# A change to a kernel

A Trainium2 kernel in raw Bass. Each change is traced through the code before it is run; then its result is given, and at the end why.

## The inputs

From the reference program:

~~~python
D_MODEL = 1024
BATCH = 1
SEQ = 1024
DEPTH = 1
MEM_LEN = 256
NORM_EPS = 1e-6
MLA_HEADS = 8
MLA_NOPE_DIM = 64
MLA_ROPE_DIM = 32
MLA_QK_DIM = MLA_NOPE_DIM + MLA_ROPE_DIM
MLA_V_DIM = 64
MLA_Q_RANK = 192
MLA_KV_RANK = 128
ROPE_BASE = 10000.0
Q_BLOCK = 128
HG_HEADS = 4
HG_KEY_DIM = 128
HG_VAL_DIM = 128
HG_CHUNK = 64
MLA_WIDTH = MLA_HEADS * MLA_V_DIM
HG_FWIDTH = HG_HEADS * HG_KEY_DIM
HG_WIDTH = HG_HEADS * HG_VAL_DIM
MIX_WIDTH = MLA_WIDTH + HG_WIDTH
IN_SIZES = (MLA_Q_RANK, MLA_KV_RANK, MLA_ROPE_DIM, HG_FWIDTH, HG_FWIDTH, HG_FWIDTH, HG_WIDTH, HG_WIDTH)
IN_WIDTH = sum(IN_SIZES)
X_HEADS = 4
X_HEAD_DIM = D_MODEL // X_HEADS
MOE_GROUPS = 8
MOE_PER_GROUP = 8
MOE_EXPERTS = MOE_GROUPS * MOE_PER_GROUP
MOE_TOP_K = 2
MOE_HIDDEN = 256
MOE_BLOCK = 128
_first_inputs = first_inputs
SSM_GROUP = 16
SSM_WIDTH = D_MODEL // 2
SSM_GROUPS = SSM_WIDTH // SSM_GROUP
SSM_STATE = 64
CONV_WIDTH = D_MODEL
CONV_K = 3
D_FF = 4 * D_MODEL
DT_MIN = 1e-3
DT_MAX = 1e-1
def setup_inputs(seed=0):
    out = dict(first_inputs(seed))
    for name, value in second_inputs(seed + 1).items():
        if name != "x":
            out[name + "_2"] = value
    return out
def setup_inputs(seed=0):
    import zlib
    import numpy as np
    out = dict(_drawn_inputs(seed))
    spreads = {}
    factors = {'norm_ffn': 8.0,
     'moe_w_group': 3.831,
     'moe_b_group': 8.0,
     'moe_w_expert': 4.103,
     'moe_b_expert': 8.0,
     'moe_w_gate': 3.809,
     'moe_w_up': 3.583,
     'moe_w_down': 3.585,
     'norm_mix_g_2': 59.373,
     'b_in_2': 59.419,
     'lam_re_2': 64.0,
     'lam_im_2': 64.0,
     'log_dt_2': 64.0,
     'ssm_b_re_2': 64.0,
     'ssm_b_im_2': 64.0,
     'ssm_c_re_2': 64.0,
     'ssm_c_im_2': 64.0,
     'ssm_d_2': 200.0,
     'w_glu_a_2': 3.276,
     'w_glu_b_2': 23.905,
     'conv_b_2': 200.0,
     'norm_mlp_g_2': 200.0,
     'norm_final_g_2': 22.885}
    for name, (base, spread) in spreads.items():
        noise = np.random.default_rng([zlib.crc32(name.encode()), seed]).standard_normal(out[name].shape)
        drawn = base * np.exp(spread * noise) if base else spread * noise
        out[name] = jnp.asarray(drawn.astype(out[name].dtype))
    for name, factor in factors.items():
        out[name] = (out[name] * factor).astype(out[name].dtype)
    return out
~~~

## The kernel

This version passes the check below. Parts that the changes do not touch are left out, as marked.

~~~python
import math
from contextlib import ExitStack
import numpy as np
import concourse.bass as bass
from concourse import mybir
P = 128
F32 = mybir.dt.float32
F32R = mybir.dt.float32r
BF16 = mybir.dt.bfloat16
I32 = mybir.dt.int32
ALU = mybir.AluOpType
ACT = mybir.ActivationFunctionType
AX = mybir.AxisListType.X
T = 1024
NT = T // P
D = 1024
KD = D // P
EPS = 1e-6
CH = 512
# ... lines 20 to 22 left out
HALF = ROPE // 2
# ... lines 24 to 27 left out
MEM = 256
XH, XD = 4, 256
G, PG, E, EH = 8, 8, 64, 256
# ... lines 31 to 33 left out
NBLK = PAIRED + OVB
# ... lines 35 to 46 left out
    def __init__(self, eng, sem, tally):
        self.eng, self.sem, self.tally = eng, sem, tally
# ... lines 49 to 54 left out
        self.nc, self.ctx, self.n, self.live, self.spent, self.held = nc, ctx, 0, [], [], []
# ... lines 56 to 60 left out
    def chain(self, name, eng):
        sem, tally = self.own[name]
        return Chain(eng, sem, tally)
    def sem(self, name):
        self.n += 1
        self.live.append(self.nc.alloc_semaphore(f"{name}_{self.n}"))
        return self.live[-1]
    def hold_sem(self, name):
        self.held.append(self.nc.alloc_semaphore(name))
        return self.held[-1]
# ... lines 71 to 73 left out
    def recycle(self, most=60):
        if len(self.live) > most:
            self.spent += self.live
            self.live = []
# ... lines 78 to 84 left out
    def keep_busy(self, bank, n):
        for _ in range(n):
            self.nc.tensor.matmul(bank[:, 0:P], self.ident[:], self.ones[:], start=True, stop=True)
def sbuf(ctx, nc, name, shape, dt=F32):
    return ctx.enter_context(nc.sbuf_tensor(name, shape, dt))
def twins(ctx, nc, name, other, shape):
    tensor = sbuf(ctx, nc, name, shape)
    return tensor, nc.alloc_sbuf_tensor_at(other, shape, F32, offset=nc.sbuf_base - 4 * math.prod(shape[1:]))
# ... lines 93 to 96 left out
    rows = a["x"][0].rearrange("(m p) d -> p m d", p=P)
# ... lines 98 to 131 left out
def norm_transpose(c, name, src, dst, gain, tiles, keep=None):
# ... lines 133 to 135 left out
        junk = sbuf(ctx, nc, f"{name}_junk", [P, D])
        ssq = sbuf(ctx, nc, f"{name}_ssq", [P, tiles])
        rstd = sbuf(ctx, nc, f"{name}_rstd", [P, tiles])
        normed = sbuf(ctx, nc, f"{name}_normed", [P, 2, D])
        ps = psum(ctx, nc, f"{name}_ps", 4)
        squared, scale_ready, row_ready, turned, evacuated = [
            c.sem(f"{name}_{x}") for x in ("squared", "scale_ready", "row_ready", "turned", "evacuated")]
        kept = [c.sem(f"{name}_kept{b}") for b in range(2)]
# ... lines 144 to 189 left out
def norm_split(c, name, src, dst, gain, tiles, room=None, loads=(), arrived=None, fetch=None,
               gain_in=None, ahead=None, first=None, stream=None, following=None, sums_of=None):
# ... lines 192 to 195 left out
    tiles = len(blocks)
    rows = lambda n: blocks[n][0][:, blocks[n][1]]
    part = lambda n, i: blocks[n][2][i][:, :, blocks[n][1] * P:(blocks[n][1] + 1) * P]
    with ExitStack() as ctx:
        ssq = sbuf(ctx, nc, f"{name}_ssq", [P, tiles])
        rstd = sbuf(ctx, nc, f"{name}_rstd", [P, tiles])
        if room is None:
            room = sbuf(ctx, nc, f"{name}_room", [P, 3 * D])[:]
        junk, normed = room[:, 2 * D:3 * D], room[:, 0:2 * D].rearrange("p (b d) -> p b d", b=2)
        ps = psum(ctx, nc, f"{name}_ps", 8)
        summed, rooted, inverted, row_ready, turned, high_ready, evacuated = [c.sem(f"{name}_{x}") for x in (
            "summed", "rooted", "inverted", "row_ready", "turned", "high_ready", "evacuated")]
# ... lines 208 to 211 left out
        sums = lambda m: ps[:, 2 * (m % 4):2 * (m % 4) + 2, :].rearrange("p b (k t) -> p (b k) t", t=P)
# ... lines 213 to 313 left out
    def __init__(self, w, rows, src, evacuate, engine, tokens=None, then=None, finish=None, after=0,
                 ready=None, tiles=None, places=None):
        self.tiles, self.places = tiles, places
        self.w, self.rows, self.evacuate, self.engine, self.then = w, rows, evacuate, engine, then
        self.src, self.nk, self.finish, self.after, self.ready = src, w.shape[1], finish, after, ready
        self.tokens = tokens or (lambda b: slice(b * P, (b + 1) * P))
class Stream:
    def __init__(self, c, ctx, name, kp=2, cuts=2, at=None):
# ... lines 322 to 332 left out
    def begin(self, sp, jobs):
        for s, (_, _, w) in enumerate(self.pieces(jobs)[:2]):
            self.load(sp, s, w)
        self.started = 2
# ... lines 337 to 339 left out
        raw, (high, _) = self.first_pieces(self.pieces(jobs)[0][2])
# ... lines 341 to 343 left out
        raw, (high, low) = self.first_pieces(self.pieces(jobs)[0][2])
        dve.wait_ge(ready, 1)
        self.c.nc.vector.tensor_tensor(low.bitcast(F32R), raw, high, ALU.subtract).then_inc(done, 1)
def project(c, name, stream, jobs, banks=8, source=None, source_at=0, side=None, following=None, fetch=None, tail=None,
            busy=(0, 0)):
# ... lines 349 to 351 left out
    n, started, before, precut = len(pieces), stream.started, list(c.arrivals), stream.precut
    tiles = [list(j.tiles or range(banks)) for j in jobs]
    places = [list(j.places or range(banks)) for j in jobs]
    multiplied = [sum(len(tiles[i]) for i, _, _ in pieces[:s]) for s in range(n + 1)]
    stream.started = stream.precut = 0
# ... lines 357 to 360 left out
        ps = psum(ctx, nc, f"{name}_ps", banks if side and side.banks else 8)
# ... lines 362 to 367 left out
        high_ready, low_ready, products = [c.sem(f"{name}_{x}") for x in ("high_ready", "low_ready", "products")]
        next_high, next_low = c.sem(f"{name}_next_high"), c.sem(f"{name}_next_low")
        emptied = {e: c.sem(f"{name}_{e}_emptied") for e in ("scalar", "vector")}
# ... lines 371 to 380 left out
        def part(s, which):
            return stream.cut[:, s % cuts, which, :, :pieces[s][2].shape[-1]]
# ... lines 383 to 524 left out
        ps = psum(ctx, nc, f"{name}_ps", 8)
        turned, high_ready, emptied = [c.sem(f"{name}_{x}") for x in ("turned", "high_ready", "emptied")]
        sums = lambda n: ps[:, n % 8].rearrange("p (k t) -> p k t", t=P)
# ... lines 528 to 551 left out
        ps = psum(ctx, nc, f"{name}_ps", 8)
        turned = c.sem(f"{name}_turned")
        out = [c.sem(f"{name}_out{e}") for e in range(2)]
        def run(eng, copy, parity):
            for n in range(parity, len(items), 2):
                eng.wait_ge(turned, n + 1)
                evacuate(n, ps[:, n % 8], copy).then_inc(out[parity], 1)
# ... lines 559 to 588 left out
        bias = sbuf(ctx, nc, f"{name}_bias", [P, n])
        total = sbuf(ctx, nc, f"{name}_total", [P, n])
        inv = sbuf(ctx, nc, f"{name}_inv", [P, n])
        scored, bias_ready, probs_ready, turned, mixed, stored = [
            c.sem(f"{name}_{x}") for x in
            ("scored", "bias_ready", "probs_ready", "turned", "mixed", "stored")]
        copied = [c.sem(f"{name}_copied{s}") for s in range(nsb)]
# ... lines 596 to 695 left out
        top, bias, total, inv = [sbuf(ctx, nc, f"{name}_{x}", [P, n]) for x in ("top", "bias", "total", "inv")]
        scored, bias_ready, probs_ready, scaled, turned, mixed, stored = [
            c.sem(f"{name}_{x}") for x in
            ("scored", "bias_ready", "probs_ready", "scaled", "turned", "mixed", "stored")]
        copied = [c.sem(f"{name}_copied{s}") for s in range(nsb)]
# ... lines 701 to 707 left out
        def due(x):
            p, e = divmod(x, 4)
            heads = [0] if x < 0 else [1] if x == 0 else [2 * p + 2] if e == 1 else [2 * p + 3] if e == 3 else []
            return x + 1 if x + 1 < n // per else None, [h for h in heads if h < MH]
# ... lines 712 to 835 left out
    meaned, rooted = c.sem(f"{name}_meaned"), c.sem(f"{name}_rooted")
# ... lines 837 to 851 left out
def wide_norm(c, name, x, junk, ssq, width, gain, store=None):
    nc = c.nc
    c.recycle()
    tiles, groups = x.shape[1], x.shape[2]
    rooted, scaled = c.sem(f"{name}_rooted"), c.sem(f"{name}_scaled")
# ... lines 857 to 887 left out
    for part in (PI_A, PI_B, PI_C):
# ... lines 889 to 892 left out
    do = c.chain("gpsimd", pool)
# ... lines 894 to 900 left out
        do(nc.gpsimd.affine_select(out=blocks(now), in_=blocks(c.ones[:]), compare_op=ALU.is_ge, fill=0.0,
                                   base=0, pattern=[[-w, P // w], [0, w]], channel_multiplier=1))
        do(nc.gpsimd.affine_select(out=blocks(now), in_=blocks(now), compare_op=ALU.is_ge, fill=0.0,
                                   base=w - 1, pattern=[[w, P // w], [0, w]], channel_multiplier=-1))
# ... lines 905 to 916 left out
        whole, mine = lies("hg_whole", [P, 2, 2, T // 2], 48), lies("hg_mine", [P, 2, T], 56)
# ... lines 918 to 920 left out
        ps = psum(ctx, nc, "hg_ps", 8)
# ... lines 922 to 925 left out
        merged, turned, copied, update, stepped, summed, evacuated = [per_slot(n) for n in (
            "merged", "turned", "copied", "update", "stepped", "summed", "evacuated")]
# ... lines 928 to 1124 left out
    def vector(self, dve, s):
        pass
    def scalar(self, act, s):
        pass
# ... lines 1129 to 1134 left out
    def gpsimd(self, pool):
        pass
# ... lines 1137 to 1145 left out
    def sums(self, m):
        ps, b = (self.tail_ps, 2 * m) if m < NT // 2 else (self.ps, 4 + 2 * (m % 2))
        return ps[:, b:b + 2].rearrange("p b (k t) -> p (b k) t", t=P)
    def part(self, m, i):
        return self.dst[i][:, :, m * P:(m + 1) * P]
# ... lines 1151 to 1200 left out
    def scalar(self, act, s):
        for m in {1: (4, 5), 2: (6,), 3: (7,)}.get(s, ()):
            self.high(act, m)
    def vector(self, dve, s):
        for m, step in {0: ((4, "scale"), (5, "scale")), 1: ((4, "low"), (6, "scale"), (5, "low"), (7, "scale")),
                        2: ((6, "low"),), 3: ((7, "low"),)}.get(s, ()):
            self.scale(dve, m) if step == "scale" else self.low(dve, m)
# ... lines 1208 to 1233 left out
    def vector(self, dve, s):
        if self.dve is None:
            self.dve = self.vector_steps(dve)
        self.turn(self.dve, s, 2.5)
    def scalar(self, act, s):
        if self.act is None:
            self.act = self.scalar_steps(act)
        self.turn(self.act, s, 1.5)
# ... lines 1242 to 1554 left out
PRODUCTS = (("A11", "B11", 0, True), ("A12", "B21", 1, True), ("S2", "T2", 0, False), ("S4", "B22", 1, True),
            ("S1", "T1", 0, False), ("S3", "T3", 1, True), ("A22", "T4", 1, False))
TAKES = ((("11", True),), (("11", False),), (("21", True),), (("12", True),), (("12", False), ("22", True)),
# ... lines 1558 to 1560 left out
SUMS_AT = {1: SUMS[0:2], 2: SUMS[2:4], 3: SUMS[4:5], 4: SUMS[5:6], 6: SUMS[6:7], 7: SUMS[7:8]}
USES = {name: q for q, names in enumerate(PRODUCTS) for name in names[:2]}
FINAL = ("11", "12", "22", "21")
SLOTS = {"B11": (0, 1), "T1": (0, 2), "B21": (1, 1), "T2": (2, 3), "T4": (2, 4), "B22": (3, 1), "T3": (3, 2)}
# ... lines 1565 to 1573 stand in the diff
class Beside:
    def opened(self, ps):
        pass
    def fetch(self, sp):
# ... lines 1578 to 1586 left out
    def scalar(self, act, g):
        pass
    def scalar_end(self, act):
        pass
    def vector(self, dve, g):
        pass
# ... lines 1593 to 1600 left out
    def vector_end(self, dve):
        pass
    def opening(self, pe):
        pass
    def before(self, pe, g):
# ... lines 1606 to 1608 left out
    def tensor_end(self, pe):
        pass
class Sevens:
    def __init__(self, c, name, units, slots, sums, a_ring, w_ring, beside, started=1, keep=False):
        self.c, self.nc, self.units, self.name, self.beside, self.started = c, c.nc, units, name, beside, started
        self.slots, self.sums, self.a_ring, self.w_ring = slots, sums, a_ring, w_ring
        sem = lambda n: (c.hold_sem if keep else c.sem)(f"{name}_{n}")
# ... lines 1616 to 1618 left out
        self.summed, self.products, self.added, self.copied, self.made = [sem(n) for n in (
            "summed", "products", "added", "copied", "made")]
        self.adds, self.copies = [], []
        adds = copies = 0
        for u, unit in enumerate(units):
# ... lines 1624 to 1630 stand in the diff
        return g // 14, g % 14 // 2, g % 2
    def at(self, u, q):
        return 7 * u + q
    def split(self, u, name, h):
# ... lines 1635 to 1669 left out
    def act_ready(self, eng, u, name, h):
        made = self.units[u].made
# ... lines 1672 to 1675 left out
    def high_a(self, act, g):
# ... lines 1677 to 1687 left out
    def high_w(self, act, g):
# ... lines 1689 to 1695 left out
    def low_a(self, dve, g):
# ... lines 1697 to 1702 left out
    def low_w(self, dve, g):
        u, q, h = self.piece(g)
        dve.wait_ge(self.w_high, g + 1)
        self.nc.vector.tensor_tensor(self.w_part(g, 1).bitcast(F32R), self.w_slot(PRODUCTS[q][1], h),
                                     self.w_part(g, 0), ALU.subtract).then_inc(self.w_low, 1)
    def sum(self, dve, u, name, h):
        nc, out = self.nc, self.a_sum(name, h)
        if name == "S1":
            self.act_ready(dve, u, "A22", h)
            self.act_ready(dve, u, "A21", h)
            if u:
                dve.wait_ge(self.a_low, self.split(u - 1, "S1", h))
            ins = nc.vector.tensor_tensor(out, self.a_block(u, "A22", h), self.a_block(u, "A21", h), ALU.subtract)
        elif name == "S2":
            if u:
                dve.wait_ge(self.a_low, self.split(u - 1, "S3", h))
# ... lines 1719 to 1721 left out
        elif name == "S4":
            dve.wait_ge(self.a_low, self.split(u, "S2", h))
            ins = nc.vector.scalar_tensor_tensor(out, self.a_block(u, "A12", h), -1.0, self.a_sum("S2", h),
                                                 ALU.mult, ALU.subtract)
        else:
            dve.wait_ge(self.a_low, self.split(u, "S4", h))
# ... lines 1728 to 1739 stand in the diff
            if first and self.units[u].free:
                self.units[u].free(eng, block)
            if first and self.units[u].made == "rows" and block == "11":
                eng.wait_ge(self.beside.rows.turned, 6)
            for tile in range(4):
                ps, at = self.ps[:, 4 * PRODUCTS[q][2] + tile], self.c_block(u, block, tile)
                eng.wait_ge(self.products, 4 * g + tile + 1)
                if mine == "scalar":
                    if len(TAKES[q]) > 1:
                        eng.wait_ge(self.added, adds + tile + 1)
                    nc.scalar.activation(at, ps, ACT.Copy, scale=-1.0 if q in NEGATIVE else 1.0).then_inc(
                        self.copied, 1)
# ... lines 1752 to 1763 stand in the diff
                    self.added, 1)
    def close(self, eng, u, q):
        for block in [b for b, first in TAKES[q] if not first]:
            for h in range(2):
                eng.wait_ge(self.added, self.adds[self.at(u, q)] + 2 * h + 2)
                self.units[u].close[1](eng, block, h).then_inc(self.made, 1)
    def bank_free(self, pe, u, q, tile):
        if q in (0, 1):
            u, q = u - 1, (4, 6)[q]
        else:
# ... lines 1774 to 1780 stand in the diff
        if n:
            pe.wait_ge(self.added, self.adds[self.at(u, q)] + 4 * (n - 1) + tile + 1)
    def multiply(self, pe, g, tile):
        u, q, h = self.piece(g)
        _, _, banks, opens = PRODUCTS[q]
# ... lines 1786 to 1795 left out
    def begin(self, sp):
        for name, slot in (("B22", 2), ("B11", 0), ("B21", 1)) if self.started else (("B11", 0), ("B22", 2), ("B21", 1)):
            for h in range(2):
                self.load(sp, 0, name, slot, h)
    def first_sums(self, pool, u):
        for name, times in (("B11", 1), ("B12", 2)):
            for h in range(2):
                self.filled(pool, u, 2, h, times)
                self.load_more(pool, u, name, 2, h)
    def added_by(self, u, q, tile):
        return self.adds[self.at(u, q)] + tile + 1
    def run(self):
        c, nc, beside = self.c, self.nc, self.beside
        units, n = self.units, 14 * len(self.units)
        with ExitStack() as ctx:
            self.ps = psum(ctx, nc, f"{self.name}_ps", 8)
            beside.opened(self.ps)
            with nc.Block() as block:
# ... lines 1814 to 1828 left out
                def _(pool):
                    c.clear()
                    for u in range(len(units)):
                        if u or not self.started:
                            self.first_sums(pool, u)
                        for name, slot, was in (("B12", 0, "B11"), ("B21", 2, "T2"), ("B12", 3, "B22")):
                            for h in range(2):
                                pool.wait_ge(self.w_low, self.split(u, was, h))
# ... lines 1837 to 1839 left out
                def _(act):
# ... lines 1841 to 1846 left out
                    for g in range(n):
                        u, q, h = self.piece(g)
                        if g + 2 < n:
                            self.high_w(act, g + 2)
                            beside.between(act, g)
                            self.high_a(act, g + 2)
                        beside.scalar(act, g)
                        if g and h == 0:
# ... lines 1855 to 1861 stand in the diff
                def _(dve):
                    for g in range(self.started, 2):
                        if not self.started:
                            self.low_a(dve, g)
                        self.low_w(dve, g)
# ... lines 1867 to 1898 left out
def mix_first(c, a, x):
    nc = c.nc
    with ExitStack() as ctx:
        s = lambda n, shape, dt=F32: sbuf(ctx, nc, n, shape, dt)
        hT, high = twins(ctx, nc, "mix_hT", "mix_high", [P, KD, T])
# ... lines 1904 to 1913 left out
        lies = lambda n, shape, kb: nc.alloc_sbuf_tensor_at(n, shape, F32, offset=home + 1024 * kb)
        with ExitStack() as hg:
# ... lines 1916 to 1921 left out
            def s(n, shape, dt=F32):
                t = nc.alloc_sbuf_tensor_at(n, shape, dt, offset=behind[0])
                behind[0] += -(-4 * math.prod(shape[1:]) // 32) * 32
                return t
# ... lines 1926 to 1950 left out
            with low_:
                stream = Stream(c, low_, "mix_w", kp=1, cuts=3)
                low_.enter_context(nc.sbuf_tensor("mix_small", [P, (behind[0] - nc.sbuf_base) // 4], F32))
# ... lines 1954 to 2005 left out
    def __init__(self, c, a, x, back, kv_jobs):
        self.c, self.a, self.x, self.back, self.kv_jobs = c, a, x, back, kv_jobs
        self.turned = MemoryTurned(c, c.memory)
        self.next_high, self.next_low = c.sem("mix_out_next_high"), c.sem("mix_out_next_low")
# ... lines 2010 to 2027 left out
    def scalar(self, act, g):
        if g == 9:
            self.turned.scalar(act, 4)
        if g == 13:
            self.turned.beside_sums(act, None, None)
    def scalar_end(self, act):
        sv = self.sevens
        act.wait_ge(sv.w_low, sv.split(0, "T1", 1))
        self.c.memory.stream.first_high(act, self.kv_jobs, self.next_high)
# ... lines 2037 to 2041 left out
    def vector_end(self, dve):
        self.c.memory.stream.first_low(dve, self.kv_jobs, self.next_high, self.next_low)
        self.c.memory.stream.precut = 1
# ... lines 2045 to 2052 left out
    def tensor_end(self, pe):
        self.turned.first_split(pe)
        self.c.keep_busy(self.turned.tail_ps[:, 0], 8)
# ... lines 2056 to 2089 left out
class MemoryTurned(Side):
    def __init__(self, c, rows):
        self.c, self.nc, self.rows = c, c.nc, rows
        self.summed, self.rooted, self.inverted, self.row_ready, self.turned, self.high_ready, self.split = [
            c.sem(f"x_mem_{n}") for n in (
                "summed", "rooted", "inverted", "row_ready", "turned", "high_ready", "split")]
    def sums(self, m):
        return self.tail_ps[:, 2 * m:2 * m + 2].rearrange("p b (k t) -> p (b k) t", t=P)
    def part(self, m, i):
        return self.rows.memT[i][:, :, m * P:(m + 1) * P]
    def scalar(self, act, s):
# ... lines 2101 to 2104 left out
        for m in range(MEM // P):
            self.nc.scalar.activation(r.junk[:], r.mem[:, m], ACT.Square,
                                      accum_out=r.ssq[:, m:m + 1]).then_inc(self.summed, 1)
# ... lines 2108 to 2123 left out
    def turn(self, pe, m):
        pe.wait_ge(self.row_ready, m + 1)
# ... lines 2126 to 2129 left out
    def beside_sums(self, act, added, before):
        for m in range(MEM // P):
            act.wait_ge(self.turned, m + 1)
            self.nc.scalar.activation(self.part(m, 0).bitcast(F32R), self.sums(m), ACT.Copy).then_inc(
                self.high_ready, 1)
    def after_sum(self, dve, b):
        if b is None:
            for m in range(MEM // P):
                dve.wait_ge(self.high_ready, m + 1)
                self.nc.vector.tensor_tensor(self.part(m, 1).bitcast(F32R), self.sums(m), self.part(m, 0),
                                             ALU.subtract).then_inc(self.split, 1)
    def last_stores(self, sp):
# ... lines 2142 to 2174 stand in the diff
            dve.wait_ge(self.rooted, m + 1)
            nc.vector.reciprocal(self.rstd[:, m:m + 1], self.rstd[:, m:m + 1]).then_inc(self.inverted, 1)
            if m >= 2:
                dve.wait_ge(self.turned, m - 1)
# ... lines 2179 to 2213 stand in the diff
        do(nc.vector.tensor_tensor(self.gain, self.gain, self.other, ALU.mult))
        for m in range(MEM // P):
            do(nc.vector.tensor_tensor(self.squares, self.keys(m), self.keys(m), ALU.mult))
            yield 1.3
            nc.vector.tensor_reduce(self.ssq[:, m], self.squares, AX, ALU.add).then_inc(self.summed, 1)
            dve.wait_ge(self.summed, m + 1)
            yield 1.1
        dve.wait_ge(self.rooted, 1)
        do(nc.vector.reciprocal(self.ssq, self.ssq))
        for m in range(MEM // P):
# ... lines 2224 to 2249 stand in the diff
    n = XH * NT
    EARLY = {n - 10: (0, True), n - 8: (0, False), n - 6: (1, True), n - 4: (1, False)}
    place = lambda i: divmod(i, NT)
    probs, probsT = rows.probs, rows.probsT
    items = [("k", m, g) for m in range(nk) for g in range(2)] + [("q", m, g) for g in range(2) for m in range(NT)]
    with ExitStack() as ctx:
# ... lines 2256 to 2258 left out
        top, bias, total, inv = [sbuf(ctx, nc, f"{name}_{x}", [P, n]) for x in ("top", "bias", "total", "inv")]
# ... lines 2260 to 2264 left out
        mixed = [c.sem(f"{name}_mixed{d}") for d in range(2)]
        copied = [c.sem(f"{name}_copied{e}") for e in range(2)]
# ... lines 2267 to 2280 left out
        def copy_probs(eng, copy, i):
            eng.wait_ge(turned, i + 1)
            g, e = divmod(i, per)
            if g >= 2:
                eng.wait_ge(mixed[1], g - 1)
            copy(probsT[:, g % 2, :, e * P:(e + 1) * P],
                 ps_t[:, i % 2, :MEM].rearrange("p (j t) -> p j t", t=P)).then_inc(copied[i % 2], 1)
        def store(eng, copy, g, d):
            h, half = divmod(g * per, NT)
            eng.wait_ge(mixed[d], g + 1)
            copy(out[:, 2 * h + d, half * P:half * P + CH], ps_o[:, (2 * g + d) % 3]).then_inc(stored[d], 1)
        with nc.Block() as block:
# ... lines 2293 to 2298 stand in the diff
            @block.tensor
            def _(pe):
                for k, (what, m, g) in enumerate(items):
# ... lines 2302 to 2308 left out
                def scores(i):
                    h, m = place(i)
                    if i == 0:
                        for e in range(2):
                            pe.wait_ge(taken_in[e], len(items) // 2)
# ... lines 2314 to 2379 left out
            def _(act):
# ... lines 2381 to 2390 left out
                for i in range(n + per + 2):
# ... lines 2392 to 2397 left out
                    if i in EARLY:
# ... lines 2399 to 2401 left out
                        (following.high_w if w else following.high_a)(act, g)
def cross_first(c, a, x):
    nc = c.nc
    kv_cols = 2 * XH * XD
    rows, base = c.memory, nc.sbuf_base
    with ExitStack() as ctx:
# ... lines 2408 to 2417 stand in the diff
        gain, other = s("x_gain", [P, 2]), s("x_other", [P, 2])
        ssq, q_ssq = s("x_ssq", [P, MEM // P, XH]), s("x_q_ssq", [P, XH, NT])
        def job(src, dst, i, w, engine):
            copy = (lambda o, t: nc.scalar.activation(o, t, ACT.Copy)) if engine == "scalar" else (
# ... lines 2422 to 2428 stand in the diff
        def fetch(sp):
# ... lines 2430 to 2457 stand in the diff
        sv = self.sevens
        if g == 11:
            for m in range(NT // 2):
                act.wait_ge(sv.added, sv.added_by(0, 4, m))
                self.first_rows.root(act, m, sv.sums[1].rearrange("p a b -> p (a b)")[:, 0:D])
    def scalar_end(self, act):
        sv, rows = self.sevens, self.first_rows
        for m in range(NT // 2, rows.ROOTED):
            act.wait_ge(sv.added, sv.added_by(0, 6, m - NT // 2))
            rows.root(act, m, sv.sums[1].rearrange("p a b -> p (a b)")[:, 0:D])
# ... lines 2468 to 2471 left out
class FirstRows:
    ROOTED, SCALED = 6, 3
    def __init__(self, c, a, x, base):
# ... lines 2475 to 2505 left out
def router(c, a, x, gain, w1, w2, slot_tok, slot_row, oend, weights, xn, early, following):
    nc, ahead_rows = c.nc, c.first_rows
    c.recycle(0)
    NE = G + E
    down = 4 * 2 * (EH // P) * D
    over_weights = lambda name, shape, back: nc.alloc_sbuf_tensor_at(name, shape, F32, offset=nc.sbuf_base - back)
    hT = over_weights("ffn_hT", [P, KD, T], 3 * down + 4 * KD * T)
# ... lines 2513 to 2517 left out
    BUF = 7
# ... lines 2519 to 2935 left out
    def __init__(self, c, a, xn, y, gain, slot_tok, slot_row, weights, gathers, oend, ov_expert, ov_count):
        self.c, self.nc, self.oend, self.ov_expert, self.ov_count = c, c.nc, oend, ov_expert, ov_count
        self.make = lambda base, banks: ExpertSteps(
            c, None, "moe", a, xn, y, gain, slot_tok, slot_row, BUFS, 1, 2, 3, weights, gathers, None, base, banks)
    def begin(self, base, routed, banks):
        self.routed = routed
        self.steps = self.make(base, banks)
        self.numbered = self.c.sem("moe_over_blocks_numbered")
        return self
# ... lines 2945 to 3001 left out
def moe_first(c, a, x):
    nc = c.nc
    xn = nc.dram_tensor("ffn_rows", [T, D], F32).ap()
# ... lines 3005 to 3227 left out
    def vector(self, dve, s):
        if self.dve is None:
            self.dve = self.vector_steps(dve)
        self.turn(self.dve, s, 100.0)
    def scalar(self, act, s):
        if self.act is None:
            self.act = self.scalar_steps(act)
        self.turn(self.act, s, 100.0)
# ... lines 3236 to 3239 left out
    def sums(self, n):
        return self.ps[:, n % 4].rearrange("p (k t) -> p k t", t=P)
# ... lines 3242 to 3286 left out
    def vector(self, dve, s):
        if self.dve is None:
            self.dve = self.vector_steps(dve)
        self.turn(self.dve, s, 5.0)
# ... lines 3291 to 3358 left out
    def scalar_end(self, act):
        sv = self.sevens
        act.wait_ge(sv.a_low, sv.split(2, "S3", 1))
        self.stream.first_high(act, self.jobs, self.next_high)
# ... lines 3363 to 3370 left out
    def tensor_end(self, pe):
        sv = self.sevens
        pe.wait_ge(sv.added, sv.added_by(2, 4, 7))
        self.c.keep_busy(sv.ps[:, 0], 12)
# ... lines 3375 to 3383 left out
    def __init__(self, spaces):
        self.x = spaces
        self.dve = self.act = None
# ... lines 3387 to 3391 left out
    def scalar(self, act, s):
        if self.act is None:
            self.act = self.scalar_steps(act)
        self.turn(self.act, s, 100.0)
# ... lines 3396 to 3491 left out
class Recurrence(Side):
    banks, per = 4, 4
    TURN_B, RESPOND, TURN_U, DRIVE, LOCAL, OUT = 0, 8, 16, 24, 32, 40
    DECAYS = 21
    AT = {TURN_B: 4, RESPOND: 6, TURN_U: 10, DRIVE: 12, LOCAL: 17, OUT: 29}
    def __init__(self, spaces, parameters):
        self.x, self.parameters = spaces, parameters
        self.dve = self.act = self.pe = self.sp = None
        self.spent = 0.0
# ... lines 3501 to 3511 left out
    def scalar(self, act, s):
        if self.act is None:
            self.act = self.scalar_steps(act)
        self.turn(self.act, s, 100.0)
# ... lines 3516 to 3668 left out
    def gpsimd(self, pool):
        x, nc = self.x, self.x.nc
        pool.wait_ge(x.made, self.DRIVE + 8)
        nc.gpsimd.memset(x.toe, 0.0).then_inc(x.toe_zero, 1)
# ... lines 3673 to 3759 left out
def mix_second(c, a, x):
# ... lines 3761 to 3764 left out
    with ExitStack() as ctx:
# ... lines 3766 to 3770 left out
        residual = nc.dram_tensor("residual", [P, NT * D], F32).ap()
# ... lines 3772 to 3776 left out
        with ExitStack() as early:
# ... lines 3778 to 3809 left out
            input_job = [Job(columns(w_in[:, 0:SW], 0), True, pair, lambda b, ps: v.tensor_tensor(
# ... lines 3811 to 3915 left out
    def sums(self, m):
        b = 4 * (m // 4) + 2 * (m % 2)
        return self.ps[:, b:b + 2].rearrange("p b (k t) -> p (b k) t", t=P)
# ... lines 3919 to 3922 left out
    def __init__(self, sevens, at, jobs_before, closing):
        self.sevens, self.at, self.before, self.closing = sevens, at, jobs_before, closing
# ... lines 3925 to 3929 left out
    def gpsimd(self, pool):
        self.sevens.first_sums(pool, 0)
# ... lines 3932 to 3945 left out
    def __init__(self, c, unit, gate, mixed, kept_gate, gate_back):
        self.nc, self.unit, self.gate, self.mixed, self.kept_gate, self.back = c.nc, unit, gate, mixed, kept_gate, gate_back
        self.closed = c.sem("last_block_closed")
# ... lines 3949 to 3959 left out
    def __init__(self, rows, final, units, fetch):
        self.rows, self.final, self.fetch, self.last = rows, final, fetch, 14 * (units - 1)
# ... lines 3962 to 3983 left out
    def scalar_end(self, act):
        sv = self.sevens
        self.final.roots(act, range(NT // 2, NT), sv.added, sv.added_by(self.last // 14, 6, 0) - 1 - NT // 2)
    def vector(self, dve, g):
        for m in {10: (0, 1), 11: (2,), 14: (4, 5)}.get(g, ()):
            self.rows.scale(dve, m)
# ... lines 3990 to 4001 left out
    def vector_end(self, dve):
        for m in range(NT // 2, NT):
            self.final.scale(dve, m)
# ... lines 4005 to 4013 left out
def out_and_mlp(c, a, x, t1, residual, moved, base):
# ... lines 4015 to 4033 left out
    for j in range(DFF // T):
        at = slice(j * T, (j + 1) * T)
        units += [Unit(normed, a["w_ff1_2"][0, :, at].rearrange("(k p) n -> p k n", p=P), hidden, True, "rows",
                       close=("vector", square)),
                  Unit(hidden, a["w_ff2_2"][0, at].rearrange("(k p) n -> p k n", p=P), x, False, "hidden")]
    room = normed[:].rearrange("p k t -> p (k t)")
    final = FinalNorm(c, a, x, room[:, 0:D], room[:, D:2 * D], fin_ssq, fin_rstd)
    back = residual.rearrange("p (m d) -> p m d", d=D)
    def fetch(sp):
# ... lines 4043 to 4050 left out
class FinalNorm:
    def __init__(self, c, a, x, gain, junk, ssq, rstd):
# ... lines 4053 to 4089 left out
def program(nc, a, out, stages=("mix", "cross", "moe", "mix2")):
    with ExitStack() as ctx:
        c = Core(nc, ctx)
        c.out, c.stored = out, c.hold_sem("result_stored")
        c.relay = c.hold_sem("s5_parameters_laid_out")
        c.relaid = nc.dram_tensor("s5_laid_out", [P, S5_RAW + 8 * P + 9 * KD], F32).ap()
        x, c.x_cut = twins(ctx, nc, "x", "x_cut", [P, NT, D])
        c.ident, c.ones, c.before, c.row = [sbuf(ctx, nc, n, [P, P]) for n in ("ident", "ones", "before", "row")]
        c.col, c.eps = [sbuf(ctx, nc, n, [P, 1]) for n in ("col", "eps")]
        c.shares = [sbuf(ctx, nc, f"moe_w{k + 1}", [P, NT]) for k in range(2)]
        c.results = nc.dram_tensor("expert_results", [2 * T, D], F32).ap()
        c.memory = MemoryRows(c, a)
        for st in stages:
# ... lines 4103 to 4119 left out
~~~

## The check

Each version is built for the chip and then run in the instruction-level simulator with its race detector on. The run must end, and the outputs must be finite and agree with the reference within bounds. A version can fail by a data race, a semaphore race, a deadlock, NaN or inf, wrong values, a read of memory that it has not written, or a refusal by the build. The simulator fills memory that was never written with NaN and refuses most reads of bytes that still belong to an earlier tile.

## Change 1, to the kernel above

~~~diff
--- before.py
+++ after.py
@@ -1565,9 +1565,10 @@
 MORE = (1, 0, 3, 1)
 RING = 3
 class Unit:
-    def __init__(self, act, w, dst, up, made=None, back=None, close=None, free=None):
+    def __init__(self, act, w, dst, up, made=None, back=None, close=None, free=None, fresh=None):
         self.act, self.w, self.dst, self.up, self.made, self.back = act, w, dst, up, made, back
         self.close, self.free = close or (None, None), free
+        self.fresh = up if fresh is None else fresh
     def half(self, block, h):
         i, j = int(block[0]) - 1, int(block[1]) - 1
         return slice(4 * j + 2 * h, 4 * j + 2 * h + 2), slice(i * CH, (i + 1) * CH)
@@ -1624,7 +1625,7 @@
             for q, takes in enumerate(TAKES):
                 self.adds.append(adds)
                 self.copies.append(copies)
-                n_copies = sum(first and unit.up for _, first in takes)
+                n_copies = sum(first and unit.fresh for _, first in takes)
                 copies += 4 * n_copies
                 adds += 4 * (len(takes) - n_copies)
     def piece(self, g):
@@ -1728,12 +1729,12 @@
             ins = nc.vector.tensor_tensor(out, self.a_block(u, "A11", h), self.a_block(u, "A21", h), ALU.subtract)
         ins.then_inc(self.summed, 1)
     def take(self, eng, u, q, mine):
-        nc, up = self.nc, self.units[u].up
+        nc, fresh = self.nc, self.units[u].fresh
         adds, copies = self.adds[self.at(u, q)], self.copies[self.at(u, q)]
         g = 14 * u + 2 * q + 1
         back = self.units[u].back
         for block, first in TAKES[q]:
-            if (first and up) != (mine == "scalar"):
+            if (first and fresh) != (mine == "scalar"):
                 continue
             if back and first:
                 eng.wait_ge(back[block], 16)
@@ -1752,12 +1753,12 @@
                     continue
                 if not first:
                     before = [n for n, t in enumerate(TAKES) if (block, True) in t][0]
-                    if up:
+                    if fresh:
                         eng.wait_ge(self.copied, self.copies[self.at(u, before)] + tile + 1)
                     else:
                         k = [b for b, f in TAKES[before]].index(block)
                         eng.wait_ge(self.added, self.adds[self.at(u, before)] + 4 * k + tile + 1)
-                elif not up and u >= 2:
+                elif not fresh and u >= 2:
                     last = [n for n, t in enumerate(TAKES) if (block, False) in t][0]
                     eng.wait_ge(self.added, self.adds[self.at(u - 2, last)] + tile + 1)
                 nc.vector.tensor_tensor(at, at, ps, ALU.subtract if q in NEGATIVE else ALU.add).then_inc(
@@ -1774,7 +1775,7 @@
             q = (0, 1, 0, 1, 2, 3, 5)[q]
         if u < 0:
             return
-        copies = [b for b, first in TAKES[q] if first and self.units[u].up]
+        copies = [b for b, first in TAKES[q] if first and self.units[u].fresh]
         if copies:
             pe.wait_ge(self.copied, self.copies[self.at(u, q)] + tile + 1)
         n = len(TAKES[q]) - len(copies)
@@ -1855,7 +1856,7 @@
                             was, q_was, _ = self.piece(g - 1)
                             if units[was].close[0] == "scalar":
                                 self.close(act, was, q_was)
-                        if h and units[u].up:
+                        if h and units[u].fresh:
                             self.take(act, u, q, "scalar")
                     beside.scalar_end(act)
                 @block.vector
@@ -2142,33 +2143,46 @@
         pass
 class RowsNorm(Side):
     banks = 6
-    def __init__(self, c, x, dst, gain, room, ssq, rstd, small_in):
+    def __init__(self, c, x, dst, gain, room, ssq, rstd, small_in, kept):
+        self.kept, self.x_kept, self.sevens = kept, [c.sem(f"x_rows{j}_kept") for j in range(4)], None
         self.c, self.x, self.dst, self.gain, self.ssq, self.rstd = c, x, dst, gain, ssq, rstd
         self.small_in = small_in
         self.junk, self.normed = room[:, 2 * D:3 * D], room[:, 0:2 * D].rearrange("p (b d) -> p b d", b=2)
-        self.summed, self.rooted, self.inverted, self.row_ready, self.turned, self.high_ready, self.split = [
-            c.hold_sem(f"x_rows_{n}") for n in (
-                "summed", "rooted", "inverted", "row_ready", "turned", "high_ready", "split")]
+        self.summed, self.rooted, self.inverted, self.row_ready, self.turned, self.copied = [
+            c.hold_sem(f"x_rows_{n}") for n in ("summed", "rooted", "inverted", "row_ready", "turned", "copied")]
     def sync(self, sp, s):
+        if s in range(4):
+            sp.dma_start(self.kept[:, 2 * s:2 * s + 2], self.x[:, 2 * s:2 * s + 2]).then_inc(self.x_kept[s], 16)
+        if s == 5:
+            sp.wait_ge(self.x_kept[0], 16)
+            sp.wait_ge(self.row_ready, 2)
+            self.sevens.begin(sp)
         if s is None:
             sp.wait_ge(*self.small_in)
+    def gpsimd(self, pool):
+        self.sevens.first_sums(pool, 0)
     def due(self, s, lag):
         return [m for m in range(NT) if 1 + 7 * m // 4 + lag == s]
     def sums(self, m):
         return self.ps[:, 2 * (m % 3):2 * (m % 3) + 2].rearrange("p b (k t) -> p (b k) t", t=P)
-    def part(self, m, i):
-        return self.dst[i][:, :, m * P:(m + 1) * P]
     def scalar(self, act, s):
         nc = self.c.nc
         for m in self.due(s, 1):
             act.wait_ge(self.turned, m + 1)
-            nc.scalar.activation(self.part(m, 0).bitcast(F32R), self.sums(m), ACT.Copy).then_inc(self.high_ready, 1)
+            nc.scalar.activation(self.dst[:, :, m * P:(m + 1) * P], self.sums(m), ACT.Copy).then_inc(self.copied, 1)
         for m in self.due(s, -1):
             nc.scalar.activation(self.junk, self.x[:, m], ACT.Square,
                                  accum_out=self.ssq[:, m:m + 1]).then_inc(self.summed, 1)
             act.wait_ge(self.summed, m + 1)
             nc.scalar.activation(self.rstd[:, m:m + 1], self.ssq[:, m:m + 1], ACT.Sqrt, bias=self.c.eps[:, 0:1],
                                  scale=1.0 / D).then_inc(self.rooted, 1)
+        if s is None:
+            act.wait_ge(self.row_ready, NT)
+            for kept in self.x_kept[1:]:
+                act.wait_ge(kept, 16)
+            act.wait_ge(self.copied, NT // 2)
+            self.sevens.high_w(act, 0)
+            self.sevens.high_a(act, 0)
     def vector(self, dve, s):
         nc = self.c.nc
         for m in self.due(s, -1):
@@ -2179,35 +2193,57 @@
             dve.wait_ge(self.inverted, m + 1)
             nc.vector.scalar_tensor_tensor(self.normed[:, m % 2], self.x[:, m], self.rstd[:, m:m + 1], self.gain,
                                            ALU.mult, ALU.mult).then_inc(self.row_ready, 1)
-        for m in self.due(s, 1):
-            dve.wait_ge(self.high_ready, m + 1)
-            nc.vector.tensor_tensor(self.part(m, 1).bitcast(F32R), self.sums(m), self.part(m, 0),
-                                    ALU.subtract).then_inc(self.split, 1)
+        if s is None:
+            self.sevens.low_w(dve, 0)
+            self.sevens.low_a(dve, 0)
     def tensor(self, pe, s):
         nc = self.c.nc
         for m in self.due(s, 0):
             pe.wait_ge(self.row_ready, m + 1)
             if m >= 3:
-                pe.wait_ge(self.split, m - 2)
+                pe.wait_ge(self.copied, m - 2)
             for k in range(KD):
                 ins = nc.tensor.transpose(self.sums(m)[:, k], self.normed[:, m % 2, k * P:(k + 1) * P], self.c.ident[:])
             ins.then_inc(self.turned, 1)
-class KeyNorm(Side):
+class KeyNorm(Beside):
     def __init__(self, c, kv, q, ssq, q_ssq, squares, junk, gain, other):
         self.c, self.kv, self.q, self.ssq, self.q_ssq, self.gain, self.other = c, kv, q, ssq, q_ssq, gain, other
         self.squares, self.junk = squares, junk
         self.dve = self.act = None
+        self.steps, self.squared = Side(), 0
         self.summed, self.rooted, self.q_summed = [c.hold_sem(f"x_k_{n}") for n in ("summed", "rooted", "q_summed")]
     def keys(self, m):
         return self.kv[:, m, 0:XH * XD].rearrange("p (h d) -> p h d", d=XD)
-    def vector(self, dve, s):
+    def vector(self, dve, g):
         if self.dve is None:
             self.dve = self.vector_steps(dve)
-        self.turn(self.dve, s, 2.5)
-    def scalar(self, act, s):
-        if self.act is None:
-            self.act = self.scalar_steps(act)
-        self.turn(self.act, s, 4.0)
+        if g:
+            self.steps.turn(self.dve, g, 1.3)
+    def vector_end(self, dve):
+        self.steps.turn(self.dve, None, 0.0)
+    def scalar(self, act, g):
+        if g == 6:
+            act.wait_ge(self.summed, MEM // P)
+            self.c.nc.scalar.activation(self.ssq, self.ssq, ACT.Sqrt, bias=self.c.eps[:, 0:1],
+                                        scale=1.0 / XD).then_inc(self.rooted, 1)
+        for block, q, k, at in (("11", 1, 0, 4), ("12", 4, 0, 10), ("22", 5, 0, 12)):
+            for half in range(2):
+                if g == at + half:
+                    self.squares_of(act, block, q, 4 * k, (2 * half, 2 * half + 1))
+    def scalar_end(self, act):
+        self.squares_of(act, "21", 6, 0, range(4))
+    def squares_of(self, act, block, q, before, tiles):
+        i, j = int(block[0]) - 1, int(block[1]) - 1
+        for tile in tiles:
+            act.wait_ge(self.sevens.added, self.sevens.added_by(0, q, before + tile))
+            for h in (2 * j, 2 * j + 1):
+                m = 4 * i + tile
+                self.c.nc.scalar.activation(self.junk[:, self.squared % 2], self.q[:, m, h * XD:(h + 1) * XD],
+                                            ACT.Square, accum_out=self.q_ssq[:, h, m:m + 1]).then_inc(
+                                                self.q_summed, 1)
+                if self.squared:
+                    act.wait_ge(self.q_summed, self.squared)
+                self.squared += 1
     def vector_steps(self, dve):
         nc = self.c.nc
         do = self.c.chain("vector", dve)
@@ -2224,26 +2260,11 @@
             do(nc.vector.tensor_tensor(self.keys(m), self.keys(m), self.ssq[:, m].unsqueeze(2).to_broadcast(
                 [P, XH, XD]), ALU.mult))
             yield 1.3
-    def scalar_steps(self, act):
-        nc = self.c.nc
-        while self.piece < 2:
-            yield None
-        act.wait_ge(self.summed, MEM // P)
-        nc.scalar.activation(self.ssq, self.ssq, ACT.Sqrt, bias=self.c.eps[:, 0:1],
-                             scale=1.0 / XD).then_inc(self.rooted, 1)
-        yield 1.0
-        do = self.c.chain("scalar", act)
-        for h in range(XH):
-            while self.piece < 4 * (h // 2 + 1):
-                yield None
-            for m in range(NT):
-                act.wait_ge(self.emptied["vector"], NT * (h // 2) + m + 1)
-                ins = nc.scalar.activation(self.junk[:, (NT * h + m) % 2], self.q[:, m, h * XD:(h + 1) * XD],
-                                           ACT.Square, accum_out=self.q_ssq[:, h, m:m + 1])
-                ins.then_inc(self.q_summed, 1)
-                if NT * h + m:
-                    act.wait_ge(self.q_summed, NT * h + m)
-                yield 0.65
+    def tensor_end(self, pe):
+        sv = self.sevens
+        pe.wait_ge(sv.added, sv.added_by(0, 4, 3))
+        pe.wait_ge(sv.copied, sv.copies[sv.at(0, 4)] + 4)
+        self.c.keep_busy(sv.ps[:, 0], 14)
 def memory_attention(c, name, q, kv, kT, qT, gain, q_ssq, out, rows, following):
     nc = c.nc
     nk, per = MEM // P, CH // P
@@ -2293,6 +2314,7 @@
             @block.sync
             def _(sp):
                 following.begin(sp)
+                following.beside.rows_back(sp)
             @block.gpsimd
             def _(pool):
                 following.first_sums(pool, 0)
@@ -2408,10 +2430,9 @@
         s = lambda n, shape, dt=F32: sbuf(ctx, nc, n, shape, dt)
         kT = s("x_kT", [P, XH * 2, MEM])
         kv = s("x_kv", [P, MEM // P, kv_cols])
-        hT, high = twins(ctx, nc, "x_hT", "x_high", [P, KD, T])
-        low = s("x_low", [P, KD, T])
+        hT = s("x_hT", [P, KD, T])
+        s("x_q_room", [P, KD, T])
         q = s("x_q", [P, NT, XH * XD])
-        pair = (high, low)
         memT, stream = rows.memT, rows.stream
         assert nc.sbuf_base == rows.stream_at
         s("x_stream_place", [P, 6 * stream.kp * CH])
@@ -2422,7 +2443,6 @@
                 lambda o, t: nc.vector.tensor_copy(o, t))
             return Job(columns(w, i), True, src, lambda b, ps: copy(dst[:, b, i * CH:(i + 1) * CH], ps), engine)
         kv_jobs = [job(memT, kv, i, a["x_w_kv"][0], "scalar") for i in range(kv_cols // CH)]
-        q_jobs = [job(pair, q, i, a["x_w_q"][0], "vector") for i in range(D // CH)]
         small_in = c.hold_sem("x_gains_in")
         small = [(t[:], a[w][0].rearrange("(j p) -> p j", p=P)) for t, w in ((gain, "x_q_norm"), (other, "x_k_norm"))]
         room = q[:].rearrange("p m d -> p (m d)")[:, 0:3 * D]
@@ -2430,28 +2450,44 @@
             with nc.allow_non_contiguous_dma("small parameters"):
                 for t, src in small:
                     sp.dma_start(t, src).then_inc(small_in, 16)
-        project(c, "x_kv_up", stream, kv_jobs, banks=MEM // P, following=q_jobs, fetch=fetch,
-                side=RowsNorm(c, x, pair, rows.gains[:, 1], room, s("x_rows_ssq", [P, NT]), s("x_rows_rstd", [P, NT]),
-                              (small_in, 16 * len(small))))
+        c.recycle(0)
+        kept = nc.dram_tensor("x_kept", [P, NT, D], F32).ap()
+        rows_norm = RowsNorm(c, x, hT, rows.gains[:, 1], room, s("x_rows_ssq", [P, NT]), s("x_rows_rstd", [P, NT]),
+                             (small_in, 16 * len(small)), kept)
         norms = KeyNorm(c, kv, q, ssq[:], q_ssq[:], kT[:].rearrange("p (a b) t -> p a (b t)", a=XH)[:, :, 0:XD],
                         rows.gains[:, :, 0:XD], gain[:], other[:])
-        project(c, "x_q_up", stream, q_jobs, side=norms, busy=(0, 14))
+        lies = lambda n, shape, kb: nc.alloc_sbuf_tensor_at(n, shape, F32, offset=base + 1024 * kb)
+        slots = [lies(f"xq_raw{i}", [P, 4, CH], kb) for i, kb in enumerate((-32, 80, 145, 120))]
+        sums = [lies(f"xq_sum{i}", [P, 4, CH], 128 + 8 * i) for i in range(2)]
+        a_ring, w_ring = lies("xq_a_ring", [P, RING, 2, 2, CH], -24), lies("xq_w_ring", [P, RING, 2, 2, CH], 56)
+        queries = Unit(hT, a["x_w_q"][0].rearrange("(k p) n -> p k n", p=P), q, False, fresh=True)
+        rows_norm.sevens = norms.sevens = Sevens(c, "x_q", [queries], slots, sums, a_ring, w_ring, norms)
+        project(c, "x_kv_up", stream, kv_jobs, banks=MEM // P, fetch=fetch, side=rows_norm)
+        norms.sevens.run()
         c.recycle(0)
         mixed = nc.alloc_sbuf_tensor_at("x_mixed", [P, KD, T], F32, offset=base + 4 * (XH * 2 * MEM + MEM // P * kv_cols))
-        sevens = cross_out(c, a, x, mixed, base)
+        sevens = cross_out(c, a, x, mixed, base, kept)
         memory_attention(c, "x_attn", q, kv, kT, hT, gain, q_ssq[:], mixed, rows, sevens)
         sevens.beside.first_rows = c.first_rows = FirstRows(c, a, x, base)
         sevens.run()
-def cross_out(c, a, x, mixed, base):
+def cross_out(c, a, x, mixed, base, kept):
     lies = lambda n, shape, kb: c.nc.alloc_sbuf_tensor_at(n, shape, F32, offset=base + 1024 * kb)
     slots = [lies(f"xo_raw{i}", [P, 4, CH], 56 + 8 * i) for i in range(4)]
     sums = [lies(f"xo_sum{i}", [P, 4, CH], 156 + 8 * i) for i in range(2)]
     a_ring, w_ring = lies("xo_a_ring", [P, RING, 2, 2, CH], 88), lies("xo_w_ring", [P, RING, 2, 2, CH], 120)
-    unit = Unit(mixed, a["x_w_o"][0].rearrange("(k p) n -> p k n", p=P), x, False)
-    beside = RowsBeside()
+    back = {block: c.sem(f"x_block{block}_back") for block in ("11", "21", "12", "22")}
+    unit = Unit(mixed, a["x_w_o"][0].rearrange("(k p) n -> p k n", p=P), x, False, back=back)
+    beside = RowsBeside(x, kept, back)
     beside.sevens = Sevens(c, "x_out", [unit], slots, sums, a_ring, w_ring, beside, 2)
     return beside.sevens
 class RowsBeside(Beside):
+    def __init__(self, x, kept, back):
+        self.x, self.kept, self.back = x, kept, back
+    def rows_back(self, sp):
+        for block, sem in self.back.items():
+            i, j = int(block[0]) - 1, int(block[1]) - 1
+            at = (slice(None), slice(i * NT // 2, (i + 1) * NT // 2), slice(j * CH, (j + 1) * CH))
+            sp.dma_start(self.x[at], self.kept[at]).then_inc(sem, 16)
     def sync(self, sp):
         self.first_rows.last_stores(sp)
     def scalar(self, act, g):
~~~

### Trace

1. The diff, in order.
 - `Unit.fresh`: a second flag beside `up`, defaulting to it.
 - `adds`/`copies` tally, `take`, `bank_free` and the scalar queue: now keyed on `fresh`.
 - `RowsNorm`: stores x to DRAM `kept` in four DMAs, with semaphores `x_kept[0..3]`. It starts the query `Sevens` at s == 5 and writes `hT` plainly, with one `copied` semaphore.
 - `KeyNorm`: becomes a `Beside`; squares run at g = 4, 5, 10 to 13 and at the end; a new `tensor_end`.
 - `memory_attention`: sync also issues `rows_back`.
 - `cross_first`: drops the high/low twins and lays raw slots at -32, 80, 145 and 120 KiB, sums at 128, `xq_a_ring` at -24 and `xq_w_ring` at 56, all relative to `base`.
 - `cross_out`/`RowsBeside`: `back` semaphores for x blocks.

2. Tally with `fresh`. Do any counts disagree for the query unit, `up=False, fresh=True`? `n_copies = sum(first and unit.fresh ...)`, and `take` sends (first and fresh) to scalar. TAKES q=0 is ("11", True): 4 copies, 0 adds. q=1 is ("11", False): 4 adds. q=4 is ("12", False) and ("22", True): 4 adds, 4 copies. `bank_free` subtracts the same copies. Other units have `fresh == up`, so their behaviour is unchanged. A first take is an activation with `scale=±1.0` into q, so q is written before the vector add reads it, and that add waits on `copied` through `copies[before] + tile + 1`. Consistent.

3. `RowsNorm` PSUM. `sums(m)` uses banks 2*(m % 3) and the next. For m = 3, PE waits `copied >= 1`, meaning row 0 has left banks 0 and 1; for m = 7 it waits 5, row 4, which has the same residue 1. Vector no longer reads these banks, so dropping `split` orphans no reader. `normed[:, m % 2]` still has the printed wait `turned >= m - 1`. Sound.

4. Restart of weights. At s None, scalar waits `row_ready >= 8`, `x_kept[1..3] >= 16` and `copied >= 4`, then runs `high_w` and `high_a` for piece 0. Vector then runs `low_w` and `low_a`. Is half of the tokens enough for piece 0's A11? A block covers CH = 512 tokens, four rows, so `copied >= 4` covers it. Later pieces come after the block of `project`. The run's `started=1` makes the vector range(1, 2) do `low_w(1)`, matching the precut piece 0.

5. `KeyNorm`. At g = 4 it waits `added_by(0, 1, 0 + tile)` for tiles 0 and 1, which vector's take supplies at g = 3. PE and vector need nothing from these squares to produce it, so no cycle shows. The junk buffers alternate, and after each square scalar waits for the previous count, so two writes to one buffer are separated. The TAKES entry for q = 5 and 6 is left out, so offset 0 there cannot be checked. `tensor_end` waits q = 4's four adds and four copies before `keep_busy` writes bank 0; q = 5 and 6 use banks 4 to 7. The bank is free.

6. Upper layout, KiB from `base`. kT is 8*256*4 B: 0 to 8. kv is 2*2048*4 B: 8 to 24. hT: 24 to 56. `x_q_room`: 56 to 88. q: 88 to 120. The stream place begins at 120, and with two K tiles is 24 KiB long, to 144. The w_ring is 3*2*2*512*4 = 24 KiB: 56 to 80, inside `x_q_room`. raw1 is 80 to 88, the rest of it. raw3 (120 to 128) and the sums (128 to 144) sit on the stream place, and `begin` loads only slots 2, 0 and 1 during `project`. raw2 starts at 145, past the small tensors of a few hundred bytes. Where memT lies is left out. Nothing printed collides here.

7. Lower layout. What are the 32 KiB under `base`? The gating treats them as x: `x_kept[0]` stores `x[:, 0:2]`, exactly 8 KiB, and raw0 is exactly 8 KiB. So raw0 equals x rows 0 and 1 only if x ends at `base`. In `program`, `x, c.x_cut = twins(...)` comes first. Then follow `c.ident, c.ones, c.before, c.row` at 512 B each (2048 B), `c.col, c.eps`, and two `shares` of 32 B. `twins` places its second name at `nc.sbuf_base - size`, so the allocator grows upwards and these constants lie above x. With the two one-column tensors padded to 32 B, as the 32-byte rounding in `mix_first` suggests, they total 2176 B. `base = nc.sbuf_base` is taken on entry to `cross_first`, after them. Anything `MemoryRows` adds would only move `base` further from x.

8. Under that layout x ends at `base - 2176` or lower. raw0 covers `base-32768 .. base-24576`, which is x bytes 2176 to 10368. Row 2 of x is bytes 8192 to 12288, so raw0 takes 2176 bytes of row 2. Is row 2 finished when B11 is loaded there? The sync queue does `sp.wait_ge(self.x_kept[0], 16)` and `sp.wait_ge(self.row_ready, 2)`, then `begin`. `row_ready >= 2` covers normalised rows 0 and 1; row 2's `scalar_tensor_tensor` reading `self.x[:, 2]` raises it to 3. The store of rows 2 and 3 signals `x_kept[1]`, which only scalar waits for, later. The Trainium skill's DMA page says two DMAs on one queue are not ordered against each other and that the completion semaphore is the ordering. So in what is printed the B11 write and the reads of row 2 have no order between them.

9. The ring. `xq_a_ring` covers `base-24576 .. base`. Its third slot is the top 8 KiB, holding ident, ones, eps and the shares. Scalar and vector write that slot for g = 2. After that `scalar` at g == 6 reads `self.c.eps` as bias, `keep_busy` reads `self.ident` and `self.ones`, and attention has transposes that need ident. `rows_back` restores only x. So even without the race, these constants are destroyed on every schedule. Could the unprinted stage lines put x directly under `base`? Nothing printed does so, and the printed allocation order says otherwise.

10. `rows_back`. It writes x from `kept` after the query run's block has ended. `take` waits `back[block] >= 16` on the first use only, which covers the block. Ordered.

11. Weighing. The tallies, banks and restart hold. The negative offsets do not fit the printed allocation: B11's load lands on row 2 of x while its store and its normalising read are not ordered with it in what is printed, and the ring later covers the constants. The first is met earlier and is likely an unordered access that the detector should report. The lost constants come second. The remaining doubt is the unprinted allocation between x and `base`. The forecast is a data race.

Verdict before the run: it fails with a data race (chance of passing: 30 in 100).

### Result

The version deadlocked.

~~~text
DeadlockException: Deadlock detected!
simulate(): machine quiescent with 12 timeline(s) still parked — deadlock:
  Core 0: ACT waits for DVE, DVE waits for ACT.
  The program has branches, so an instruction said to be still to come may never run.
  Core 0: ACT is stuck at I-8244 (Activation, kernel.py:1688): x_q_summed_151 (Sem159) is 4 and must be >= 5. DVE I-8438 (TensorScalarPtr, kernel.py:1725) would add 1, but comes 5 instructions after I-8429, where DVE is stuck; 3 more instructions would add to it.
  Core 0: DVE is stuck at I-8429 (Reciprocal, kernel.py:2258): x_k_rooted (Sem137) is 0 and must be >= 1. ACT I-8285 (Activation, kernel.py:2227) would add 1, but comes 24 instructions after I-8244, where ACT is stuck.
  Core 0: PE is stuck at I-8664 (EventSemaphore, just before kernel.py:1794): x_q_w_low_150 (Sem158) is 5 and must be >= 6. DVE I-8434 (TensorTensor, kernel.py:1707) would add 1, but comes 3 instructions after I-8429, where DVE is stuck; 8 more instructions would add to it.
  Core 0: SP is stuck at I-8941 (EventSemaphore, just before kernel.py:1666): barrier_Pool_Activation_PE_DVE_SP_release (Sem97) is 0 and m
~~~

## Trying a fix

ACT waits for `x_q_summed` 5, the first S4 half, at `high_a(6)`, called in iteration `g == 4`. DVE adds it only after its Reciprocal, which waits for `x_k_rooted` 1. ACT raises that in `scalar` at `g == 6`, later in its queue: a cycle. DVE gets there after two reductions, dealt out by `turn(self.dve, g, 1.3)`. `if g == 6` set it off. With DVE's wait left where it is, the root must precede `high_a(6)`: `g == 3` is the last such hook, and DVE had reached its Reciprocal without S4. PE's wait only follows. The SP line is cut.

Steps 7 to 9 hold another address fault: `base` lies above the constants, so -32 and -24 KiB miss x. Those two tensors need x's own start.

~~~diff
--- before.py
+++ after.py
@@ -2223,5 +2223,5 @@
         self.steps.turn(self.dve, None, 0.0)
     def scalar(self, act, g):
-        if g == 6:
+        if g == 3:
             act.wait_ge(self.summed, MEM // P)
             self.c.nc.scalar.activation(self.ssq, self.ssq, ACT.Sqrt, bias=self.c.eps[:, 0:1],
@@ -2458,7 +2458,9 @@
                         rows.gains[:, :, 0:XD], gain[:], other[:])
         lies = lambda n, shape, kb: nc.alloc_sbuf_tensor_at(n, shape, F32, offset=base + 1024 * kb)
-        slots = [lies(f"xq_raw{i}", [P, 4, CH], kb) for i, kb in enumerate((-32, 80, 145, 120))]
+        over_x = lambda n, shape, kb: nc.alloc_sbuf_tensor_at(n, shape, F32, offset=c.x_at + 1024 * kb)
+        slots = [over_x("xq_raw0", [P, 4, CH], 0)]
+        slots += [lies(f"xq_raw{i + 1}", [P, 4, CH], kb) for i, kb in enumerate((80, 145, 120))]
         sums = [lies(f"xq_sum{i}", [P, 4, CH], 128 + 8 * i) for i in range(2)]
-        a_ring, w_ring = lies("xq_a_ring", [P, RING, 2, 2, CH], -24), lies("xq_w_ring", [P, RING, 2, 2, CH], 56)
+        a_ring, w_ring = over_x("xq_a_ring", [P, RING, 2, 2, CH], 8), lies("xq_w_ring", [P, RING, 2, 2, CH], 56)
         queries = Unit(hT, a["x_w_q"][0].rearrange("(k p) n -> p k n", p=P), q, False, fresh=True)
         rows_norm.sevens = norms.sevens = Sevens(c, "x_q", [queries], slots, sums, a_ring, w_ring, norms)
@@ -4131,4 +4133,5 @@
         c.relaid = nc.dram_tensor("s5_laid_out", [P, S5_RAW + 8 * P + 9 * KD], F32).ap()
         x, c.x_cut = twins(ctx, nc, "x", "x_cut", [P, NT, D])
+        c.x_at = nc.sbuf_base - 4 * NT * D
         c.ident, c.ones, c.before, c.row = [sbuf(ctx, nc, n, [P, P]) for n in ("ident", "ones", "before", "row")]
         c.col, c.eps = [sbuf(ctx, nc, n, [P, 1]) for n in ("col", "eps")]
~~~

At `g == 3` ACT waits for two reductions that DVE performs before its Reciprocal, so ACT roots first and the cycle opens. `xq_raw0` now takes exactly rows 0 and 1 of x, and the 24 KiB ring rows 2 to 7, as the waits assume; the constants survive. The query squares from `g == 4` wait for DVE's takes, whose place in the left-out loop is unseen. Unprinted addresses of the memory rows could hide another overlap. Chance of passing: 66 in 100.

The patched version passed the check.

The pass confirms that rooting at `g == 3` opens the cycle in the simulator; nothing was run on a chip. The patch cures that fault. It gives up only the later place of the root. Nor is `g == 3` "the last such hook": `beside.between(act, g)` at g = 4 also comes before `high_a(6)` and could carry the root. Nor do -32 and -24 KiB "miss x": under step 8's layout both tensors start inside x, 2176 bytes past the rows meant, and only the ring runs on over the constants. The address hunk was not tested alone, so its need is not proven.

## Why change 1 failed

A wait placed on one in-order queue must not stand in front of work that the other queue needs before it can raise the awaited count. The Trainium skill's PSUM page says that the ScalarE and VectorE queues are strict FIFO, so the wait cycle would hang a chip too.

The old kernel raised `rooted` from `piece` 2, after DVE's `summed`, in a `project`, which has none of the S1 to S4 sums.

The trace in hindsight. Step 5 went wrong: "PE and vector need nothing from these squares to produce it, so no cycle shows". It tested only the waits ACT makes on DVE for the squares, and left the opposite wait, `dve.wait_ge(self.rooted, 1)`, unvisited. Step 9 even named the `g == 6` action, but only for its bias. `turn` and the DVE loop are left out, so only the message fixes that DVE stopped before the sum for piece 6.

Steps 7 to 9 named a second fault in the addresses. The patched version takes them from `c.x_at`, so it no longer has that layout; by the printed allocation order the fault is likely, but no run showed it. The places where a ring over the constants would show, eps at `g == 6` and ident in `tensor_end`, come after the point where the first run stopped.

Step 8's "no order" is too broad for the store: within one ring, a later packet's write does come after an earlier packet's read, though nothing is ordered across engines. The printed report names a deadlock and no race, so ranking the race first was wrong.

To carry over. When side work is moved onto queues that feed each other, write for each wait which piece index issues its increment, and check that the other queue can reach that index without anything placed behind the wait.
